# A change to a kernel

A Trainium2 kernel in raw Bass for eight cores. Each change is traced through the code before it is run; then its result is given, and at the end why.

## The inputs

From the reference program:

~~~python
D_MODEL = 1024
BATCH = 8
SEQ = 2048
DEPTH = 4
FOX_HEAD_DIM = 64
FOX_WIDTH = D_MODEL // 2
N_FOX_HEADS = FOX_WIDTH // FOX_HEAD_DIM
CONV_WIDTH = D_MODEL // 2
CONV_KERNEL = 3
N_MEM_HEADS = 4
MEM_HEAD_DIM = 128
MEM_WIDTH = N_MEM_HEADS * MEM_HEAD_DIM
MEM_TOKENS = 256
D_FF = -(-(8 * D_MODEL) // (3 * 256)) * 256
Q_BLOCK = 128
EPS = 1e-6
IN_SPLITS = (FOX_WIDTH, FOX_WIDTH, FOX_WIDTH, N_FOX_HEADS, CONV_WIDTH, CONV_WIDTH, CONV_WIDTH, D_MODEL, D_MODEL)
IN_WIDTH = sum(IN_SPLITS)
kernel_name = "fox_shortconv_gated_hybrid"
def setup_inputs(seed: int = 0) -> dict:
    key = jax.random.key(seed)
    ks = jax.random.split(key, 24)
    L, D = DEPTH, D_MODEL
    def w(k, shape, fan_in):
        return jax.random.normal(k, shape, jnp.float32) * (fan_in ** -0.5)
    def gain(k, shape):
        return 1.0 + 0.05 * jax.random.normal(k, shape, jnp.float32)
    return {
        "x": jax.random.normal(ks[0], (BATCH, SEQ, D), jnp.float32),
        "mem": jax.random.normal(ks[1], (BATCH, MEM_TOKENS, D), jnp.float32),
        "norm_mix": gain(ks[2], (L, D)),
        "w_in": w(ks[3], (L, D, IN_WIDTH), D),
        "b_f": 2.0 + 0.5 * jax.random.normal(ks[4], (L, N_FOX_HEADS), jnp.float32),
        "q_gain": gain(ks[5], (L, FOX_HEAD_DIM)),
        "k_gain": gain(ks[6], (L, FOX_HEAD_DIM)),
        "conv_w": w(ks[7], (L, CONV_KERNEL, CONV_WIDTH), CONV_KERNEL),
        "w_up_a": w(ks[8], (L, FOX_WIDTH, D), FOX_WIDTH),
        "w_up_b": w(ks[9], (L, CONV_WIDTH, D), CONV_WIDTH),
        "w_o": w(ks[10], (L, D, D), 2 * D),
        "norm_mem_q": gain(ks[11], (L, D)),
        "norm_mem_kv": gain(ks[12], (L, D)),
        "w_cq": w(ks[13], (L, D, MEM_WIDTH), D),
        "w_ckv": w(ks[14], (L, D, 2 * MEM_WIDTH), D),
        "cq_gain": gain(ks[15], (L, MEM_HEAD_DIM)),
        "ck_gain": gain(ks[16], (L, MEM_HEAD_DIM)),
        "w_co": w(ks[17], (L, MEM_WIDTH, D), MEM_WIDTH),
        "norm_ffn": gain(ks[18], (L, D)),
        "w_gu": w(ks[19], (L, D, 2 * D_FF), D),
        "w_down": w(ks[20], (L, D_FF, D), D_FF),
    }
~~~

## The kernel

This version passes the check below. Parts that the changes do not touch are left out, as marked.

~~~python
import numpy as np
import ml_dtypes
from contextlib import ExitStack
from dataclasses import dataclass
import concourse.bass as bass
import concourse.mybir as mybir
from concourse.bass_utils import run_bass_kernel_spmd
F32 = mybir.dt.float32
BF16 = mybir.dt.bfloat16
AF = mybir.ActivationFunctionType
ALU = mybir.AluOpType
D = 1024
T = 2048
DEPTH = 4
NB = 8
MEMT = 256
DFF = 2816
EPS = 1e-6
PV_GMIX, PV_GMQ, PV_GMKV, PV_GFFN = 0, 32, 64, 96
PV_QG, PV_KG, PV_CQG, PV_CKG = 128, 132, 136, 140
PV_CONV = 144
PV_BF = 192
PV_N = 196
PARTS = ((0, 11), (11, 11))
NW = 9
PANELS = {"qkv": (4, 3072, 3), "conv": (4, 3072, 3), "gate": (8, 3072, 3), "wo": (4, 2048, 2), "cq": (2, 2048, 2),
          "ck": (2, 2048, 2), "cv": (2, 2048, 2), "co": (2, 2048, 2), "gu": (22, 2048, 2), "down": (8, 2816, 3)}
def _host_consts():
    cb = np.zeros((128, 516), np.float32)
    cb[:64, :64] = 1.0 / 64
    cb[64:128, 64:128] = 1.0 / 64
    cb[:, 128:256] = 1.0 / 128
    cb[:, 256:384] = 1.0 / 1024
    cb[:, 384:512] = 1.0
    for g in range(4):
        for pr in range(4):
            for t in range(3):
                cb[32 * g + 3 * (2 * pr + g % 2) + t, 512 + pr] = -1.0
    return cb.astype(ml_dtypes.bfloat16)
# ... lines 40 to 57 left out
def _rows(w, kc):
    return w.reshape(DEPTH, kc, 128, w.shape[2]).transpose(0, 2, 1, 3)
# ... lines 60 to 63 left out
    def cols(w, starts, n):
        return np.concatenate([w[..., s:s + n] for s in starts], axis=-1).reshape(DEPTH, 128, -1)
# ... lines 66 to 81 left out
class Points:
    def __init__(self, nc, es):
        self.nc, self.es = nc, es
        self.sems, self.n, self.count_at = {}, {}, {}
    def mark(self, name, *key, by=1):
        if name not in self.sems:
            self.sems[name] = self.es.enter_context(self.nc.semaphore("s_" + name))
        self.n[name] = self.n.get(name, 0) + by
        self.count_at[(name,) + key] = self.n[name]
        return self.sems[name], by
    def restart(self):
        self.n = {}
class Inst:
    def then_inc(self, sem, by):
        return self
class Counting:
    def op(self, *args, **kw):
        return Inst()
# ... lines 100 to 102 left out
    def __init__(self, e, points):
        self.e, self.points, self.counting, self.come = e, points, isinstance(e, Counting), {}
    def wait_ge(self, name, *key):
        if self.counting:
            return
        v = self.points.count_at[(name,) + key]
        if self.come.get(name, 0) < v:
            self.e.wait_ge(self.points.sems[name], v)
            self.come[name] = v
    def free(self, place):
        for point in place[1]:
            self.wait_ge(*point)
        return place[0]
class Ring:
    def __init__(self, places, freed=None):
        self.places, self.i, self.freed = places, 0, {} if freed is None else freed
    def take(self, *free_at):
        p = self.places[self.i % len(self.places)]
        self.i += 1
        parts = p if isinstance(p, tuple) else (p,)
        before = []
        for q in parts:
            before += [point for point in self.freed.get(q, ()) if point not in before]
            self.freed[q] = free_at
        return parts[0], before
# ... lines 128 to 134 left out
    def __init__(self, add, order):
        self.add, self.order, self.next = add, order, 0
        self.busy, self.free_at = [False] * NW, [None] * NW
        self.cursor, self.at, self.used = 0, {}, []
# ... lines 139 to 154 left out
    def need(self, l, what, *a):
        key = (l, what) + a
        if key not in self.used:
            self.used.append(key)
        if not self.order:
            return 0
        assert key in self.at, ("no place for a panel before its use", key, self.busy, self.order[self.next])
        return self.at[key]
    def release(self, point, l, what, *a):
        if not self.order:
            return
        s = self.at.pop((l, what) + a)
        for q in range(s, s + PANELS[what][2]):
            self.busy[q], self.free_at[q] = False, point
        self.pump()
def plan(order=()):
    out = []
    bank_free = {}
    def add(kind, l, a, **res):
        out.append(Unit(kind, l, a, res))
    W = Weights(add, order)
    b8 = Ring(list(range(8)), bank_free)
# ... lines 177 to 180 left out
    xy = Ring([6, 7], bank_free)
    pj = [b8]
    obank, dbank = Ring([4], bank_free), Ring([5], bank_free)
    tiles = {}
    tmp, tr, tg, ty = Ring([0, 1, 2, 3], tiles), Ring([0, 1], tiles), Ring([2], tiles), Ring([3], tiles)
    sq, pt, psum, xb, raw = Ring([0, 1]), Ring([0, 1, 2, 3]), Ring([0, 1]), Ring([0, 1]), Ring([0, 1])
    def norm_a(l, w, tb):
        add("norm_a", l, (w, tb), p=[pt.take(("pe_nst", l, w, tb)) for _ in range(4)])
    def norm_b(l, w, tb, banks):
        add("norm_b", l, (w, tb), B=banks.take(("act_rl", l, w, tb)), t=tmp.take(("dve_u", l, w, tb, 7)))
    def f(l, tb):
        add("f", l, (tb,), B=pj[0].take(("act_fe", l, tb)), t=tmp.take(("dve_scan", l, tb)), c=tmp.take(("dve_ct", l, tb)),
            s=[psum.take((f"sp_ct{tb}", l)) for _ in range(2)])
    uses = {}
    def used_qkv(l, pr, point):
        uses[(l, pr)] = uses.get((l, pr), 0) + 1
        if uses[(l, pr)] == 12:
            W.release(point, l, "qkv", pr)
    def qk_a(l, pr, tb, which):
        add("qk_a", l, (pr, tb, which), w=W.need(l, "qkv", pr), B=pj[0].take(("dve_raw", l, pr, tb, which)),
            q=sq.take(("pe_qst", l, pr, tb, which)), x=raw.take(("dve_qk", l, pr, tb, which)))
        used_qkv(l, pr, ("pe_qk", l, pr, tb, which))
    def qk_b(l, pr, tb, which):
        add("qk_b", l, (pr, tb, which), B=pj[0].take(("act_qrsl", l, pr, tb, which)),
            t=tr.take(("dve_qk", l, pr, tb, which)))
    def v(l, pr, g):
        add("v", l, (pr, g), w=W.need(l, "qkv", pr), B=pj[0].take(("dve_v", l, pr, g)))
        used_qkv(l, pr, ("pe_v", l, pr, g))
    gs = {}
    def conv(l, c, tb, n):
        w = W.need(l, "conv", c)
        if n == 0:
            gs[0] = tg.take(("dve_cz", l, c, tb))
            add("conv", l, (c, tb, n), w=w, B=pj[0].take(("act_cc", l, c, tb)), g=gs[0])
        elif n == 1:
            gs[1], x = ty.take(("dve_cout", l, c, tb)), xb.take()[0]
            add("conv", l, (c, tb, n), w=w, B=pj[0].take(("dve_cz", l, c, tb)), g=gs[0], y=gs[1], x=(x, 1 - x))
        else:
            add("conv", l, (c, tb, n), w=w, B=pj[0].take(("dve_cout", l, c, tb)), y=gs[1])
            if tb == 3:
                W.release(("pe_conv", l, c, 3, 2), l, "conv", c)
    def score(l, pr, j, ii):
        add("score", l, (pr, j, ii), B=[spair.take(("act_exp", l, pr, j, ii, n)) for n in range(2)],
            p=[pt.take(("pe_sum" if ii >= 2 * j else "pe_pv", l, pr, j, ii), *([("dve_ps", l, pr, j, ii)] if j or ii else []))
               for _ in range(2)])
    def exp1(l, pr, j, ii):
        add("exp1", l, (pr, j, ii), s=psum.take(("pe_sum", l, pr, j, ii)) if j or ii else None)
    ob = {}
    def pv(l, pr, j, ii):
        if ii == 0:
            ob[0], ob[1] = obank.take(("dve_fin", l, pr, j)), dbank.take(("act_finl", l, pr, j))
        add("pv", l, (pr, j, ii), B=ob[0])
    def sums(l, pr, j, ii):
        add("sum", l, (pr, j, ii), B=ob[1])
    def fin(l, pr, j):
        add("fin", l, (pr, j), t=tr.take(("dve_fin", l, pr, j)))
    def proj(l, o, m, tb, w, banks):
        add("out", l, (o, m, tb), w=w, B=banks.take(("dve_res", l, o, m, tb)))
    def wo(l, tb):
        for m in range(8):
            proj(l, 0, m, tb, W.need(l, "wo", m // 2, tb // 2), b6)
            if tb % 2 == 1 and m % 2 == 1:
                W.release(("pe_out", l, 0, m, tb), l, "wo", m // 2, tb // 2)
    def co(l, tb, m0, m1):
        for m in range(m0, m1):
            proj(l, 1, m, tb, W.need(l, "co", m // 4, tb // 2), b6)
            if tb % 2 == 1 and m % 4 == 3:
                W.release(("pe_out", l, 1, m, tb), l, "co", m // 4, tb // 2)
    def down(l, part, tbs, again):
        for mp in range(4):
            w = W.need(l, "down", part * 4 + mp, again)
            for m in (2 * mp, 2 * mp + 1):
                for tb in tbs:
                    proj(l, 2 + part, m, tb, w, b8)
            W.release(("pe_out", l, 2 + part, m, tb), l, "down", part * 4 + mp, again)
            yield
    def ffn(l, c, tb, again, last):
        add("ffn", l, (c, tb), w=W.need(l, "gu", c, again), Bg=b8.take(("act_silu", l, c, tb)),
            Bu=b8.take(("dve_act", l, c, tb)), t=tmp.take(("dve_act", l, c, tb)))
        if last:
            W.release(("pe_ffn", l, c, tb), l, "gu", c, again)
# ... lines 262 to 279 left out
    def cqs(l, half):
        for n in range(half * 8, half * 8 + 9):
            if n < half * 8 + 8:
                h = n % 4
                add("mq1", l, (n,), w=W.need(l, "cq", h // 2, half), B=b6.take(("dve_mq", l, n)), q=sq.take(("pe_mqst", l, n)))
                if n % 8 == 5 or n % 8 == 7:
                    W.release(("pe_mq", l, n), l, "cq", h // 2, half)
            if n > half * 8:
                add("mq2", l, (n - 1,), B=b6.take(("act_mql", l, n - 1)), t=tmp.take(("dve_mq", l, n - 1)))
    def mq3(l, n):
        add("mq3", l, (n,), B=mpair.take(("act_mexp", l, n)), p=pt.take(("pe_mo", l, n)), s=psum.take(("pe_mo", l, n)))
    def mq4(l, n):
        add("mq4", l, (n,), Bo=b6.take(("dve_mo", l, n)), Bd=b6.take(("act_dnl", l, n)), t=tmp.take(("dve_mo", l, n)))
    def steps(l, half, others):
        for n in range(half * 8, half * 8 + 9):
            if n < half * 8 + 8:
                mq3(l, n)
            next(others, None)
            if n > half * 8:
                mq4(l, n - 1)
        for _ in others:
            pass
    def run(pieces, n=1):
        for _ in range(n):
            next(pieces, None)
    W.pump()
    for tb in range(4):
        add("xload", 0, (tb,))
    for l in range(DEPTH):
        add("first", l, ())
        def qkv(pr, tb):
            for w in (0, 1):
                qk_a(l, pr, tb, w)
            v(l, pr, tb)
            for w in (0, 1):
                qk_b(l, pr, tb, w)
        def convs(c, tb):
            for n in range(3):
                conv(l, c, tb, n)
        if l == 0:
            norm_a(l, 0, 0)
            norm_b(l, 0, 0, b8)
            f(l, 0)
            qkv(0, 0)
            norm_a(l, 0, 1)
            convs(0, 0)
            norm_b(l, 0, 1, b8)
            f(l, 1)
            qkv(0, 1)
            norm_a(l, 0, 2)
            convs(0, 1)
            norm_b(l, 0, 2, b8)
            norm_a(l, 0, 3)
        else:
            qkv(0, 0)
            f(l, 0)
            norm_b(l, 0, 2, b8)
            norm_a(l, 0, 3)
            qkv(0, 1)
            f(l, 1)
            convs(0, 0)
            convs(0, 1)
        norm_b(l, 0, 3, b8)
        qkv(0, 2)
        f(l, 2)
        qkv(0, 3)
        f(l, 3)
        pj[0] = xy
        rest = [(c, tb, n) for c in range(4) for tb in range(4) for n in range(3)][6:]
        def pieces(pr):
            for n in range(20):
                tb, d = n // 5, n % 5
                if pr == 3 or d > 2:
                    if rest:
                        conv(l, *rest.pop(0))
                    if pr < 3 and d == 3:
                        qk_b(l, pr + 1, tb, 1)
                elif d == 1:
                    v(l, pr + 1, tb)
                    qk_b(l, pr + 1, tb, 0)
                else:
                    qk_a(l, pr + 1, tb, d // 2)
                yield
        late, unsummed = [], []
        def values():
            pr, j, ii = late.pop(0)
            pv(l, pr, j, ii)
            unsummed.append((pr, j, ii))
            while len(unsummed) > (0 if ii >= 2 * j else 1):
                sums(l, *unsummed.pop(0))
            if ii == 2 * j + 1:
                fin(l, pr, j)
        for pr in range(4):
# ... lines 373 to 382 left out
        pj[0] = b8
        def gates_of(half):
            for m in range(8):
                w = W.need(l, "gate", m, half)
                for tb in (2 * half, 2 * half + 1):
                    add("gate", l, (m, tb), w=w, Bga=b6.take(("act_ga", l, m, tb)), Bua=b6.take(("dve_ma", l, m, tb)),
                        Bgb=b6.take(("act_gb", l, m, tb)), Bub=b6.take(("dve_mb", l, m, tb)),
                        ta=tmp.take(("dve_merge", l, m, tb)), tb=tmp.take(("dve_merge", l, m, tb)))
                    if tb % 2 == 1:
                        W.release(("pe_ub", l, m, tb), l, "gate", m, half)
                    yield
        kv = memkv(l)
        for n, _ in enumerate(gates_of(0)):
            if n >= 2:
                run(kv)
        for _ in kv:
# ... lines 399 to 409 left out
        def pairs(g):
            for n, _ in enumerate(g):
                if n % 3 != 1:
                    yield
# ... lines 414 to 425 left out
        def chunks(cs, tbs, again):
            for c in cs:
                for tb in tbs:
                    ffn6(l, c, tb, again, tb == tbs[-1])
                    yield
        def ffn6(l, c, tb, again, last):
            add("ffn", l, (c, tb), w=W.need(l, "gu", c, again), Bg=b6.take(("act_silu", l, c, tb)),
                Bu=b6.take(("dve_act", l, c, tb)), t=tmp.take(("dve_act", l, c, tb)))
            if last:
                W.release(("pe_ffn", l, c, tb), l, "gu", c, again)
# ... lines 436 to 439 left out
        def some(g, n):
            for _ in range(n):
                next(g)
                yield
# ... lines 444 to 451 left out
        for _ in e:
# ... lines 453 to 459 left out
        for _ in down(l, 0, (0, 1, 2, 3), 0):
# ... lines 461 to 464 left out
        for _ in down(l, 1, (0, 1), 0):
# ... lines 466 to 474 left out
        for _ in d:
# ... lines 476 to 481 left out
def build():
    nc = bass.Bass("TRN2", target_bir_lowering=False)
    x_d = nc.dram_tensor("x", [4, 128, 8, 512], F32, kind="ExternalInput").ap()
    mem_d = nc.dram_tensor("mem", [128, 8 * MEMT], F32, kind="ExternalInput").ap()
    cbf_d = nc.dram_tensor("cbf", [128, 516], BF16, kind="ExternalInput").ap()
    pv_d = nc.dram_tensor("pvec", [128, PV_N], F32, kind="ExternalInput").ap()
    wf_d = nc.dram_tensor("wf", [128, DEPTH * 64], F32, kind="ExternalInput").ap()
    W = {n: nc.dram_tensor(n, [DEPTH, k, 128, c], F32, kind="ExternalInput").ap() for n, (k, c, _) in PANELS.items()}
    out_d = nc.dram_tensor("out", [8, 4, 128, 512], F32, kind="ExternalOutput").ap()
    ct_d = nc.dram_tensor("ct", [DEPTH, 8, 3, T], BF16).ap()
    with ExitStack() as es:
        def sb(name, shape, dt):
            return es.enter_context(nc.sbuf_tensor(name, shape, dt))
        hT = sb("hT", [128, 8, T], F32)
        uT = sb("uT", [128, 8, T], BF16)
        KV = sb("KV", [128, 24576], BF16)
        WS = sb("WS", [128, NW * 1024], BF16)
        tmp = sb("tmp", [128, 4, 512], F32)
        PT = sb("PT", [128, 4, 2, 512], BF16)
        PS = sb("PS", [128, 2, 2, 512], BF16)
        sq = sb("sq", [128, 2, 512], BF16)
        L = sb("L", [128, 4, 8, 128], BF16)
        R = sb("R", [128, T], BF16)
        XB = sb("XB", [128, 2, 514], F32)
        raw = sb("raw", [128, 2, 512], F32)
# ... lines 507 to 512 left out
        ps = es.enter_context(nc.psum_tensor("ps", [128, 8, 512], F32))
        BD64, ONES128, ONESD, ONE1 = (cbf[:, 128 * i:128 * i + 128] for i in range(4))
        K = [KV[:, s * 2048:(s + 1) * 2048] for s in range(2)]
        V = [KV[:, 4096 + s * 2048:4096 + (s + 1) * 2048].rearrange("p (i c) -> p i c", c=128) for s in range(2)]
        MERGED = KV[:, 0:8192].rearrange("p (c t) -> p c t", c=8)
        QA = KV[:, 8192:16384].rearrange("p (c t) -> p c t", c=4)
        COUT = KV[:, 16384:24576].rearrange("p (c t) -> p c t", c=4)
        ACTT = KV[:, 0:22528].rearrange("p (c t) -> p c t", c=11)
        XBf = XB[:, :, :].rearrange("p a b -> p (a b)").bitcast(BF16)
        KMT = XBf[:, 0:1024].rearrange("p (h t) -> p h t", h=4)
        VM = XBf[:, 1024:2048].rearrange("p (i c) -> p i c", i=2)
        MRAW = PT[:, :, :, :].rearrange("p a b c -> p (a b c)").bitcast(F32).rearrange("p (k t) -> p k t", k=8)
        MEMNT = PS[:, :, :, :].rearrange("p a b c -> p (a b c)").rearrange("p (k t) -> p k t", k=8)
        ct3 = PS[:, :, :, :].rearrange("p a b c -> p (a b) c")
        def pcol(c):
            return pv[:, c:c + 1]
        def tbs(tb):
            return slice(tb * 512, (tb + 1) * 512)
        def panel(w, cols, off, kc, n):
            return WS[:, w * 1024:w * 1024 + cols].rearrange("p (k n) -> p k n", k=kc)[:, :, off:off + n]
        pts = Points(nc, es)
        mark = pts.mark
        units = plan()
        loads, qbank = {}, {}
        LAST = (3, 3, 7)
        def tensor_program(pe):
            def proj(b, wv, rhs, nk, u_of, *done):
                for k in range(nk):
                    if u_of is not None:
                        pe.wait_ge("dve_u", *u_of, k)
                    i = pe.e.matmul(ps[:, b, :], lhsT=wv[:, k, :], rhs=rhs(k), start=k == 0, stop=k == nk - 1)
                i.then_inc(*mark(*done))
            def loaded(w):
                pe.wait_ge(f"dma_w{w}", *loads[w])
            for u in units:
# ... lines 548 to 550 left out
                elif k == "norm_b":
                    w, tb = a
                    b = pe.free(r["B"])
                    for n in range(4):
                        pe.wait_ge("dve_nsum", l, w, tb, n // 2)
                        i = pe.e.matmul(ps[:, b, :], lhsT=ONESD, rhs=PT[:, normp[(l, w, tb)][n // 2 * 2], n % 2, :], start=n == 0,
                                        stop=n == 3)
                    i.then_inc(*mark("pe_nst", l, w, tb))
                elif k == "f":
                    tb, = a
                    b = pe.free(r["B"])
                    pe.wait_ge("dma_wf")
                    for c in range(8):
                        pe.wait_ge("dve_u", l, 0, tb, c)
                        i = pe.e.matmul(ps[0:8, b, :], lhsT=wf[:, l, c, :], rhs=uT[:, c, tbs(tb)], start=c == 0, stop=c == 7)
                    i.then_inc(*mark("pe_f", l, tb))
# ... lines 567 to 757 left out
        def scalar_program(act):
            def fn(out, in_, func, *done, **kw):
                act.e.activation(out=out, in_=in_, func=func, **kw).then_inc(*mark(*done))
            def rsqrt(t, b, n, *name):
                fn(t, ps[:, b, 0:n], AF.Ln, name[0] + "l", *name[1:], bias=pv2[:, 12:13], scale=1.0)
                act.wait_ge(name[0] + "l", *name[1:])
                fn(t, t, AF.Exp, name[0], *name[1:], scale=-0.5)
            act.wait_ge("dve_pv2")
            for u in units:
                k, l, a, r = u.kind, u.l, u.a, u.r
                if k == "norm_a":
                    w, tb = a
                    normp[(l,) + a] = [p[0] for p in r["p"]]
                    for q in range(4):
# ... lines 772 to 775 left out
                            act.wait_ge("dve_res", l - 1, 3, 2 * q + 1, tb)
                        else:
                            act.wait_ge("dve_res", l, w - 1, 2 * q + 1, tb)
                        fn(PT[:, p, :, :], hT[:, 2 * q:2 * q + 2, tbs(tb)], AF.Square, "act_nsq", l, w, tb, q)
                elif k == "norm_b":
                    w, tb = a
                    t = act.free(r["t"])
                    act.wait_ge("pe_nst", l, w, tb)
                    rsqrt(tmp[:, t, :], r["B"][0], 512, "act_r", l, w, tb)
                elif k == "f":
# ... lines 786 to 788 left out
                    fn(t, ps[0:8, r["B"][0], :], AF.Exp, "act_fe", l, tb, bias=pv2[0:8, 8 + l:9 + l], scale=-1.0)
                    act.wait_ge("act_fe", l, tb)
                    fn(t, t, AF.Ln, "act_fl", l, tb, bias=pv2[0:8, 13:14], scale=1.0)
                elif k == "qk_a":
# ... lines 793 to 885 left out
        def vector_program(dve):
# ... lines 887 to 896 left out
            for u in units:
                k, l, a, r = u.kind, u.l, u.a, u.r
                if k == "norm_a":
                    w, tb = a
                    p = [q[0] for q in r["p"]]
                    for n in range(2):
                        dve.wait_ge("act_nsq", l, w, tb, 2 * n + 1)
                        dve.e.tensor_tensor(out=PT[:, p[2 * n], :, :], in0=PT[:, p[2 * n], :, :], in1=PT[:, p[2 * n + 1], :, :],
                                            op=ALU.add).then_inc(*mark("dve_nsum", l, w, tb, n))
                elif k == "norm_b":
                    w, tb = a
                    base = (PV_GMIX, PV_GMQ, PV_GFFN)[w] + l * 8
                    if w == 0 and l:
# ... lines 910 to 912 left out
                    elif w == 2:
                        dve.wait_ge("pe_mq", l, tb * 4 + 3)
                    dve.wait_ge("act_r", l, w, tb)
                    for c in range(8):
                        dve.e.scalar_tensor_tensor(out=uT[:, c, tbs(tb)], in0=hT[:, c, tbs(tb)], scalar=pcol(base + c),
                                                   in1=tmp[:, r["t"][0], :], op0=ALU.mult, op1=ALU.mult
                                                   ).then_inc(*mark("dve_u", l, w, tb, c))
                elif k == "f":
                    tb, = a
                    t, c = tmp[0:8, r["t"][0], :], tmp[0:8, dve.free(r["c"]), :]
                    dve.wait_ge("act_fl", l, tb)
                    if tb:
                        dve.wait_ge("dve_carry", l, tb - 1)
                    dve.e.tensor_tensor_scan(out=c, data0=t, data1=t, initial=0.0 if tb == 0 else sm[0:8, tb - 1:tb],
                                             op0=ALU.add, op1=ALU.max).then_inc(*mark("dve_scan", l, tb))
                    dve.wait_ge("dve_scan", l, tb)
                    if tb < 3:
                        dve.e.tensor_copy(out=sm[0:8, tb:tb + 1], in_=c[:, 511:512]).then_inc(*mark("dve_carry", l, tb))
                        dve.wait_ge("dve_carry", l, tb)
                    for s in r["s"]:
                        dve.free(s)
                    for n in range(3):
                        dve.e.tensor_copy(out=ct3[0:8, n, :], in_=c).then_inc(
                            *(mark("dve_ct", l, tb) if n == 2 else mark("dve_ctn", l, tb, n)))
                        if n < 2:
                            dve.wait_ge("dve_ctn", l, tb, n)
                            dve.e.tensor_tensor(out=c, in0=c, in1=ct3[0:8, n, :], op=ALU.subtract).then_inc(*mark("dve_cf", l, tb, n))
                            dve.wait_ge("dve_cf", l, tb, n)
                elif k == "qk_a":
                    rtile[(l,) + a] = dve.free(r["x"])
                    dve.wait_ge("pe_qk", l, *a)
                    dve.e.tensor_copy(out=raw[:, r["x"][0], :], in_=ps[:, r["B"][0], :]).then_inc(*mark("dve_raw", l, *a))
                elif k == "qk_b":
                    pr, tb, which = a
                    if l:
                        dve.wait_ge("pe_out", l - 1, 3, 7, 3)
                    if which == 1 and pr > 1:
                        dve.wait_ge("pe_s", l, pr - 2, 3, 7, 1)
                    dst = QA[:, pr, tbs(tb)] if which == 0 else K[pr % 2][:, tbs(tb)]
                    dve.wait_ge("act_qrs", l, *a)
# ... lines 953 to 956 left out
                elif k == "v":
                    pr, g = a
                    if l:
                        dve.wait_ge("pe_out", l - 1, 3, 7, 3)
                    if pr > 1:
                        dve.wait_ge("pe_pv", l, pr - 2, 3, 7)
                    dve.wait_ge("pe_v", l, pr, g)
                    dve.e.tensor_copy(out=V[pr % 2][:, 4 * g:4 * g + 4, :],
                                      in_=ps[:, r["B"][0], :].rearrange("p (a b) -> p a b", b=128)).then_inc(*mark("dve_v", l, pr, g))
                elif k == "exp1" and r["s"] is not None:
# ... lines 967 to 969 left out
                    c0 = 128 * (2 * ii + 1 - 4 * j) if diag else 0
                    dve.wait_ge("pool_mask" if diag else "act_exp", l, *a, 1)
                    dve.e.tensor_tensor(out=PS[:, s, :, c0:512], in0=PT[:, p[0], :, c0:512], in1=PT[:, p[1], :, c0:512],
                                        op=ALU.add).then_inc(*mark("dve_ps", l, *a))
# ... lines 974 to 978 left out
                elif k == "conv":
                    c, tb, n = a
                    w0, w1, w2 = (pcol(PV_CONV + (l * 3 + i) * 4 + c) for i in range(3))
                    if n == 1:
                        x, before = r["x"]
                        if l:
                            dve.wait_ge("pe_mo", l - 1, 15)
                            dve.wait_ge("pe_out", l - 1, 3, 7, 3)
                        if tb == 0:
                            dve.e.memset(ap=XB[:, x, 0:2], constant=0.0).then_inc(*mark("dve_xb0", l, c, tb))
                        else:
                            dve.wait_ge("dve_cz", l, c, tb - 1)
                            dve.e.tensor_copy(out=XB[:, x, 0:2], in_=XB[:, before, 512:514]).then_inc(*mark("dve_xb0", l, c, tb))
                        dve.wait_ge("act_cc", l, c, tb)
                        dve.wait_ge("pe_conv", l, *a)
                        dve.e.tensor_tensor(out=XB[:, x, 2:514], in0=ps[:, r["B"][0], :], in1=tmp[:, r["g"][0], :],
                                            op=ALU.mult).then_inc(*mark("dve_cz", l, c, tb))
                        y = tmp[:, dve.free(r["y"]), :]
                        dve.wait_ge("dve_xb0", l, c, tb)
                        dve.wait_ge("dve_cz", l, c, tb)
                        dve.e.tensor_scalar(out=y, in0=XB[:, x, 0:512], scalar1=w0, scalar2=None,
                                            op0=ALU.mult).then_inc(*mark("dve_y", l, c, tb, 0))
                        dve.wait_ge("dve_y", l, c, tb, 0)
                        dve.e.scalar_tensor_tensor(out=y, in0=XB[:, x, 1:513], scalar=w1, in1=y, op0=ALU.mult,
                                                   op1=ALU.add).then_inc(*mark("dve_y", l, c, tb, 1))
                        dve.wait_ge("dve_y", l, c, tb, 1)
                        dve.e.scalar_tensor_tensor(out=y, in0=XB[:, x, 2:514], scalar=w2, in1=y, op0=ALU.mult,
                                                   op1=ALU.add).then_inc(*mark("dve_y", l, c, tb, 2))
                    elif n == 2:
                        dve.wait_ge("dve_y", l, c, tb, 2)
                        dve.wait_ge("pe_conv", l, *a)
                        dve.e.tensor_tensor(out=COUT[:, c, tbs(tb)], in0=ps[:, r["B"][0], :], in1=tmp[:, r["y"][0], :],
                                            op=ALU.mult).then_inc(*mark("dve_cout", l, c, tb))
                elif k == "gate":
                    m, tb = a
# ... lines 1014 to 1022 left out
                    else:
                        dve.wait_ge("pe_out", l, 0, 7, 1)
                    dve.wait_ge("dve_ma", l, m, tb)
                    dve.wait_ge("dve_mb", l, m, tb)
# ... lines 1027 to 1033 left out
                    dve.e.tensor_tensor(out=hT[:, m, tbs(tb)], in0=ps[:, r["B"][0], :], in1=hT[:, m, tbs(tb)],
                                        op=ALU.add).then_inc(*mark("dve_res", l, o, m, tb))
# ... lines 1036 to 1082 left out
        def gpsimd_program(pool):
            pool.e.dma_start(out=wf[:, :, :, :].rearrange("p l k n -> p (l k n)"), in_=wf_d[:, :]).then_inc(*mark("dma_wf", by=16))
            pool.wait_ge("sp_x02")
            for u in units:
                k, l, a, r = u.kind, u.l, u.a, u.r
                if k == "load":
                    w, before = r["w"]
                    for point in before:
                        pool.wait_ge(*point)
                    cols = PANELS[a[0]][1]
                    pool.e.dma_start(out=WS[:, w * 1024:w * 1024 + cols], in_=W[a[0]][l, a[1]], max_dma_last_dim=2048
                                     ).then_inc(*mark(f"dma_w{w}", l, *a, by=16))
                elif k == "qk_a":
                    x = raw[:, r["x"][0], :]
                    q = pool.free(r["q"])
                    pool.wait_ge("dve_raw", l, *a)
                    pool.e.tensor_tensor(out=sq[:, q, :], in0=x, in1=x, op=ALU.mult).then_inc(*mark("pool_qsq", l, *a))
                elif k == "exp1":
                    pr, j, ii = a
                    if ii >= 2 * j:
                        for n in range(2):
                            c0 = 128 * (2 * ii + n - 4 * j)
                            pm = PT[:, ptile[(l,) + a][n], :, c0:c0 + 128]
                            pool.wait_ge("act_exp", l, *a, n)
                            pool.e.affine_select(out=pm, in_=pm, pattern=[[0, 2], [1, 128]], compare_op=ALU.is_ge, fill=0.0,
                                                 base=0, channel_multiplier=-1).then_inc(*mark("pool_mask", l, *a, n))
        def sync_program(sp):
            for dst, src in ((cbf, cbf_d), (pv, pv_d)):
                sp.e.dma_start(out=dst[:, :], in_=src[:, :]).then_inc(*mark("sp_const", by=16))
            for u in units:
                k, l, a, r = u.kind, u.l, u.a, u.r
                if k == "xload":
                    tb, = a
                    if tb in (1, 2):
                        sp.wait_ge(f"dma_w{(0, 3)[tb - 1]}", 0, ("qkv", "conv")[tb - 1], 0)
                    for q in range(4):
                        sp.e.dma_start(out=hT[:, 2 * q:2 * q + 2, tbs(tb)], in_=x_d[tb, :, 2 * q:2 * q + 2, :]
                                       ).then_inc(*mark(f"sp_x{tb}{q}", by=16))
                elif k == "f":
                    tb, = a
                    sp.wait_ge("dve_ct", l, tb)
                    sp.e.dma_start(out=ct_d[l, :, :, tbs(tb)], in_=ct3[0:8, 0:3, :]).then_inc(*mark(f"sp_ct{tb}", l, by=16))
                    sp.wait_ge(f"sp_ct{tb}", l)
                    if l:
                        sp.wait_ge("pe_s", l - 1, *LAST, 1)
                    sp.wait_ge("dve_L")
                    sp.wait_ge("dve_R")
                    for g in range(4):
                        rows = ct_d[l].rearrange("h t n -> (h t) n")
                        sp.e.dma_start(out=R[32 * g:32 * g + 24, tbs(tb)], in_=rows[:, tbs(tb)]).then_inc(*mark(f"sp_lr{tb}", l, by=16))
                        for pr in range(4):
                            keys = ct_d[l, 2 * pr + g % 2, :, tbs(tb)].rearrange("t (i two s) -> t i two s", two=2, s=128)
                            sp.e.dma_start(out=L[32 * g + 24:32 * g + 27, pr, 2 * tb:2 * tb + 2, :], in_=keys[:, :, g // 2, :]
                                           ).then_inc(*mark(f"sp_lr{tb}", l, by=16))
                elif k == "memr" or (k == "memn" and l):
                    sp.wait_ge("pe_sum", l, *LAST)
                    sp.e.dma_start(out=PT[:, :, :, :].rearrange("p a b c -> p (a b c)").bitcast(F32), in_=mem_d[:, :]
                                   ).then_inc(*mark("sp_mem", l, by=16))
# ... lines 1141 to 1145 left out
        qsq, ptile, pstile, mtile, normp, sbank, rtile = {}, {}, {}, {}, {}, {}, {}
# ... lines 1147 to 1150 left out
        block = es.enter_context(nc.Block())
# ... lines 1152 to 1157 left out
def make_in_maps(inputs):
    ws = _host_panels({n: np.asarray(v, dtype=np.float32) for n, v in inputs.items()})
    cbf, pvec = _host_consts(), _host_pvec(inputs)
    x, mem = np.asarray(inputs["x"], np.float32), np.asarray(inputs["mem"], np.float32)
    maps = []
    for b in range(x.shape[0]):
        m = {"x": np.ascontiguousarray(x[b].reshape(4, 512, 8, 128).transpose(0, 3, 2, 1)),
             "mem": np.ascontiguousarray(mem[b].reshape(MEMT, 8, 128).transpose(2, 1, 0)).reshape(128, 8 * MEMT),
             "cbf": cbf, "pvec": pvec}
        m.update(ws)
        maps.append(m)
    return maps
def kernel(**inputs):
    inputs = {k: np.asarray(v) for k, v in inputs.items()}
    nc = build()
    maps = make_in_maps(inputs)
    res = run_bass_kernel_spmd(nc, maps, core_ids=list(range(NB)))
    out = np.stack([np.asarray(r["out"], dtype=np.float32).transpose(1, 3, 0, 2).reshape(T, D) for r in res.results], axis=0)
    return out
~~~

## The check

Each version is built for the chip and then run in the instruction-level simulator with its race detector on. The run must end, and the outputs must be finite and agree with the reference within bounds. A version can fail by a data race, a semaphore race, a deadlock, NaN or inf, wrong values, a read of memory that it has not written, or a refusal by the build. The simulator fills memory that was never written with NaN and refuses most reads of bytes that still belong to an earlier tile. The race detector takes semaphore waits and drains, with what follows from them, as order. Queue order serves between TensorE's matmuls and transposes, except in the row-tile case below; on another engine it does not order a compute instruction's write after an earlier compute instruction's read, whatever the distance. It also counts as data races, when nothing orders them, two engines on one PSUM bank and 32-partition quadrant, reads included; two matmuls from different row tiles of one tiling mode into one bank and quadrant; and two Pool instructions in which different Q7 cores both read or both write the same 16 partitions, the cores being counted from each operand's start partition. A wait on an engine's compute instruction covers its earlier compute instructions. Most reads of SBUF or PSUM bytes last written under another tensor's name are refused, padding included.

## Change 1, to the kernel above

~~~diff
--- before.py
+++ after.py
@@ -183,14 +183,22 @@
     obank, dbank = Ring([4], bank_free), Ring([5], bank_free)
     tiles = {}
     tmp, tr, tg, ty = Ring([0, 1, 2, 3], tiles), Ring([0, 1], tiles), Ring([2], tiles), Ring([3], tiles)
-    sq, pt, psum, xb, raw = Ring([0, 1]), Ring([0, 1, 2, 3]), Ring([0, 1]), Ring([0, 1]), Ring([0, 1])
+    npt = Ring([4, 5, 6, 7])
+    sq, pt, psum, raw = Ring([0, 1]), Ring([0, 1, 2, 3]), Ring([0, 1]), Ring([0, 1])
+    nt = {}
     def norm_a(l, w, tb):
-        add("norm_a", l, (w, tb), p=[pt.take(("pe_nst", l, w, tb)) for _ in range(4)])
-    def norm_b(l, w, tb, banks):
-        add("norm_b", l, (w, tb), B=banks.take(("act_rl", l, w, tb)), t=tmp.take(("dve_u", l, w, tb, 7)))
+        tiles_of = npt if w == 0 and tb > 1 else pt
+        add("norm_a", l, (w, tb), p=[tiles_of.take(("pe_nst", l, w, tb)) for _ in range(4)])
+    def norm_b(l, w, tb, banks, parts=1):
+        nt[(w, tb)] = (tmp if parts == 1 else tg).take(("dve_u", l, w, tb, 7))
+        add("norm_b", l, (w, tb), B=banks.take(("act_rl", l, w, tb)), t=nt[(w, tb)])
+        if parts == 1:
+            norm_u(l, w, tb, 0, 1)
+    def norm_u(l, w, tb, part, parts):
+        n = 8 // parts
+        add("norm_u", l, (w, tb), t=nt[(w, tb)], c=range(part * n, part * n + n))
     def f(l, tb):
-        add("f", l, (tb,), B=pj[0].take(("act_fe", l, tb)), t=tmp.take(("dve_scan", l, tb)), c=tmp.take(("dve_ct", l, tb)),
-            s=[psum.take((f"sp_ct{tb}", l)) for _ in range(2)])
+        add("f", l, (tb,), B=pj[0].take(("act_fe", l, tb)), t=tmp.take(("dve_scan", l, tb)), c=tmp.take(("pool_ct", l, tb)))
     uses = {}
     def used_qkv(l, pr, point):
         uses[(l, pr)] = uses.get((l, pr), 0) + 1
@@ -213,8 +221,8 @@
             gs[0] = tg.take(("dve_cz", l, c, tb))
             add("conv", l, (c, tb, n), w=w, B=pj[0].take(("act_cc", l, c, tb)), g=gs[0])
         elif n == 1:
-            gs[1], x = ty.take(("dve_cout", l, c, tb)), xb.take()[0]
-            add("conv", l, (c, tb, n), w=w, B=pj[0].take(("dve_cz", l, c, tb)), g=gs[0], y=gs[1], x=(x, 1 - x))
+            gs[1] = ty.take(("dve_cout", l, c, tb))
+            add("conv", l, (c, tb, n), w=w, B=pj[0].take(("dve_cz", l, c, tb)), g=gs[0], y=gs[1])
         else:
             add("conv", l, (c, tb, n), w=w, B=pj[0].take(("dve_cout", l, c, tb)), y=gs[1])
             if tb == 3:
@@ -307,10 +315,11 @@
         add("xload", 0, (tb,))
     for l in range(DEPTH):
         add("first", l, ())
-        def qkv(pr, tb):
+        def qkv_a(pr, tb):
             for w in (0, 1):
                 qk_a(l, pr, tb, w)
             v(l, pr, tb)
+        def qkv_b(pr, tb):
             for w in (0, 1):
                 qk_b(l, pr, tb, w)
         def convs(c, tb):
@@ -319,46 +328,76 @@
         if l == 0:
             norm_a(l, 0, 0)
             norm_b(l, 0, 0, b8)
+            qkv_a(0, 0)
             f(l, 0)
-            qkv(0, 0)
             norm_a(l, 0, 1)
+            qkv_b(0, 0)
             convs(0, 0)
             norm_b(l, 0, 1, b8)
+            convs(1, 0)
+            qkv_a(0, 1)
             f(l, 1)
-            qkv(0, 1)
             norm_a(l, 0, 2)
+            qkv_b(0, 1)
             convs(0, 1)
             norm_b(l, 0, 2, b8)
+            convs(1, 1)
             norm_a(l, 0, 3)
+            rest = [(0, 2), (0, 3), (1, 2), (1, 3)] + [(c, tb) for c in (2, 3) for tb in range(4)]
         else:
-            qkv(0, 0)
+            qkv_a(0, 0)
             f(l, 0)
-            norm_b(l, 0, 2, b8)
+            norm_b(l, 0, 2, b8, 2)
+            qkv_b(0, 0)
+            norm_u(l, 0, 2, 0, 2)
+            qkv_a(0, 1)
+            norm_u(l, 0, 2, 1, 2)
             norm_a(l, 0, 3)
-            qkv(0, 1)
             f(l, 1)
+            qkv_b(0, 1)
             convs(0, 0)
-            convs(0, 1)
-        norm_b(l, 0, 3, b8)
-        qkv(0, 2)
-        f(l, 2)
-        qkv(0, 3)
-        f(l, 3)
+            rest = [(c, tb) for c in range(4) for tb in range(4)][1:]
+        rest = [x + (n,) for x in rest for n in range(3)]
         pj[0] = xy
-        rest = [(c, tb, n) for c in range(4) for tb in range(4) for n in range(3)][6:]
+        owed = []
+        def piece(kind, *a):
+            if kind == "conv":
+                conv(l, *a)
+            elif kind == "f":
+                f(l, *a)
+            elif kind == "v":
+                v(l, *a)
+            else:
+                qk_a(l, *a)
+            for b in owed:
+                qk_b(l, *b)
+            owed[:] = [a] if kind == "qk" else []
+        def block(pr, tb):
+            return [("qk", pr, tb, 0), ("v", pr, tb), ("qk", pr, tb, 1)]
+        def some_conv(n):
+            taken, rest[:] = rest[:n], rest[n:]
+            return [("conv",) + x for x in taken]
+        def spread(xs, ys):
+            n, m = len(xs), len(ys)
+            return [x for _, x in sorted([((i + .5) / n, x) for i, x in enumerate(xs)] + [((i + .4) / m, y) for i, y in enumerate(ys)])]
         def pieces(pr):
+            if pr == 0:
+                ps = block(0, 2) + [("f", 2)] + some_conv(3) + block(0, 3) + [("f", 3)] + some_conv(3)
+                for tb in range(4):
+                    ps += block(1, tb)
+            elif pr < 3:
+                ps = spread([x for tb in range(4) for x in block(pr + 1, tb)], some_conv(len(rest) // (5 - pr) if l else 6))
+            else:
+                ps = some_conv(len(rest))
+            done = 0
             for n in range(20):
-                tb, d = n // 5, n % 5
-                if pr == 3 or d > 2:
-                    if rest:
-                        conv(l, *rest.pop(0))
-                    if pr < 3 and d == 3:
-                        qk_b(l, pr + 1, tb, 1)
-                elif d == 1:
-                    v(l, pr + 1, tb)
-                    qk_b(l, pr + 1, tb, 0)
-                else:
-                    qk_a(l, pr + 1, tb, d // 2)
+                if pr == 0 and n == 1:
+                    norm_b(l, 0, 3, xy, 2)
+                if pr == 0 and n in (1, 2):
+                    norm_u(l, 0, 3, n - 1, 2)
+                while done < len(ps) and done * 20 < (n + 1) * len(ps):
+                    piece(*ps[done])
+                    done += 1
                 yield
         late, unsummed = [], []
         def values():
@@ -523,7 +562,8 @@
         VM = XBf[:, 1024:2048].rearrange("p (i c) -> p i c", i=2)
         MRAW = PT[:, :, :, :].rearrange("p a b c -> p (a b c)").bitcast(F32).rearrange("p (k t) -> p k t", k=8)
         MEMNT = PS[:, :, :, :].rearrange("p a b c -> p (a b c)").rearrange("p (k t) -> p k t", k=8)
-        ct3 = PS[:, :, :, :].rearrange("p a b c -> p (a b) c")
+        ct3 = COUT[:, 3, 512:2048].rearrange("p (n t) -> p n t", n=3)
+        NT = [PT[:, i, :, :] for i in range(4)] + [KV[:, c:c + 1024].rearrange("p (a b) -> p a b", a=2) for c in (2048, 3072, 6144, 7168)]
         def pcol(c):
             return pv[:, c:c + 1]
         def tbs(tb):
@@ -553,7 +593,7 @@
                     b = pe.free(r["B"])
                     for n in range(4):
                         pe.wait_ge("dve_nsum", l, w, tb, n // 2)
-                        i = pe.e.matmul(ps[:, b, :], lhsT=ONESD, rhs=PT[:, normp[(l, w, tb)][n // 2 * 2], n % 2, :], start=n == 0,
+                        i = pe.e.matmul(ps[:, b, :], lhsT=ONESD, rhs=NT[normp[(l, w, tb)][n // 2 * 2]][:, n % 2, :], start=n == 0,
                                         stop=n == 3)
                     i.then_inc(*mark("pe_nst", l, w, tb))
                 elif k == "f":
@@ -776,7 +816,9 @@
                             act.wait_ge("dve_res", l - 1, 3, 2 * q + 1, tb)
                         else:
                             act.wait_ge("dve_res", l, w - 1, 2 * q + 1, tb)
-                        fn(PT[:, p, :, :], hT[:, 2 * q:2 * q + 2, tbs(tb)], AF.Square, "act_nsq", l, w, tb, q)
+                        if l and p > 3:
+                            act.wait_ge("pe_out", l - 1, 3, 7, 3)
+                        fn(NT[p], hT[:, 2 * q:2 * q + 2, tbs(tb)], AF.Square, "act_nsq", l, w, tb, q)
                 elif k == "norm_b":
                     w, tb = a
                     t = act.free(r["t"])
@@ -901,9 +943,9 @@
                     p = [q[0] for q in r["p"]]
                     for n in range(2):
                         dve.wait_ge("act_nsq", l, w, tb, 2 * n + 1)
-                        dve.e.tensor_tensor(out=PT[:, p[2 * n], :, :], in0=PT[:, p[2 * n], :, :], in1=PT[:, p[2 * n + 1], :, :],
+                        dve.e.tensor_tensor(out=NT[p[2 * n]], in0=NT[p[2 * n]], in1=NT[p[2 * n + 1]],
                                             op=ALU.add).then_inc(*mark("dve_nsum", l, w, tb, n))
-                elif k == "norm_b":
+                elif k == "norm_u":
                     w, tb = a
                     base = (PV_GMIX, PV_GMQ, PV_GFFN)[w] + l * 8
                     if w == 0 and l:
@@ -913,7 +955,7 @@
                     elif w == 2:
                         dve.wait_ge("pe_mq", l, tb * 4 + 3)
                     dve.wait_ge("act_r", l, w, tb)
-                    for c in range(8):
+                    for c in r["c"]:
                         dve.e.scalar_tensor_tensor(out=uT[:, c, tbs(tb)], in0=hT[:, c, tbs(tb)], scalar=pcol(base + c),
                                                    in1=tmp[:, r["t"][0], :], op0=ALU.mult, op1=ALU.mult
                                                    ).then_inc(*mark("dve_u", l, w, tb, c))
@@ -928,16 +970,6 @@
                     dve.wait_ge("dve_scan", l, tb)
                     if tb < 3:
                         dve.e.tensor_copy(out=sm[0:8, tb:tb + 1], in_=c[:, 511:512]).then_inc(*mark("dve_carry", l, tb))
-                        dve.wait_ge("dve_carry", l, tb)
-                    for s in r["s"]:
-                        dve.free(s)
-                    for n in range(3):
-                        dve.e.tensor_copy(out=ct3[0:8, n, :], in_=c).then_inc(
-                            *(mark("dve_ct", l, tb) if n == 2 else mark("dve_ctn", l, tb, n)))
-                        if n < 2:
-                            dve.wait_ge("dve_ctn", l, tb, n)
-                            dve.e.tensor_tensor(out=c, in0=c, in1=ct3[0:8, n, :], op=ALU.subtract).then_inc(*mark("dve_cf", l, tb, n))
-                            dve.wait_ge("dve_cf", l, tb, n)
                 elif k == "qk_a":
                     rtile[(l,) + a] = dve.free(r["x"])
                     dve.wait_ge("pe_qk", l, *a)
@@ -946,6 +978,8 @@
                     pr, tb, which = a
                     if l:
                         dve.wait_ge("pe_out", l - 1, 3, 7, 3)
+                    if pr == 1:
+                        dve.wait_ge("pe_nst", l, 0, 3)
                     if which == 1 and pr > 1:
                         dve.wait_ge("pe_s", l, pr - 2, 3, 7, 1)
                     dst = QA[:, pr, tbs(tb)] if which == 0 else K[pr % 2][:, tbs(tb)]
@@ -958,6 +992,8 @@
                     pr, g = a
                     if l:
                         dve.wait_ge("pe_out", l - 1, 3, 7, 3)
+                    if pr == 1:
+                        dve.wait_ge("pe_nst", l, 0, 3)
                     if pr > 1:
                         dve.wait_ge("pe_pv", l, pr - 2, 3, 7)
                     dve.wait_ge("pe_v", l, pr, g)
@@ -980,15 +1016,16 @@
                     c, tb, n = a
                     w0, w1, w2 = (pcol(PV_CONV + (l * 3 + i) * 4 + c) for i in range(3))
                     if n == 1:
-                        x, before = r["x"]
+                        x = c % 2
                         if l:
                             dve.wait_ge("pe_mo", l - 1, 15)
                             dve.wait_ge("pe_out", l - 1, 3, 7, 3)
                         if tb == 0:
                             dve.e.memset(ap=XB[:, x, 0:2], constant=0.0).then_inc(*mark("dve_xb0", l, c, tb))
                         else:
-                            dve.wait_ge("dve_cz", l, c, tb - 1)
-                            dve.e.tensor_copy(out=XB[:, x, 0:2], in_=XB[:, before, 512:514]).then_inc(*mark("dve_xb0", l, c, tb))
+                            dve.wait_ge("dve_y", l, c, tb - 1, 2)
+                            dve.e.tensor_copy(out=XB[:, x, 0:2], in_=XB[:, x, 512:514]).then_inc(*mark("dve_xb0", l, c, tb))
+                        dve.wait_ge("dve_xb0", l, c, tb)
                         dve.wait_ge("act_cc", l, c, tb)
                         dve.wait_ge("pe_conv", l, *a)
                         dve.e.tensor_tensor(out=XB[:, x, 2:514], in0=ps[:, r["B"][0], :], in1=tmp[:, r["g"][0], :],
@@ -1007,6 +1044,8 @@
                     elif n == 2:
                         dve.wait_ge("dve_y", l, c, tb, 2)
                         dve.wait_ge("pe_conv", l, *a)
+                        if c == 3:
+                            dve.wait_ge("sp_ct3", l)
                         dve.e.tensor_tensor(out=COUT[:, c, tbs(tb)], in0=ps[:, r["B"][0], :], in1=tmp[:, r["y"][0], :],
                                             op=ALU.mult).then_inc(*mark("dve_cout", l, c, tb))
                 elif k == "gate":
@@ -1092,6 +1131,23 @@
                     cols = PANELS[a[0]][1]
                     pool.e.dma_start(out=WS[:, w * 1024:w * 1024 + cols], in_=W[a[0]][l, a[1]], max_dma_last_dim=2048
                                      ).then_inc(*mark(f"dma_w{w}", l, *a, by=16))
+                elif k == "f":
+                    tb, = a
+                    c = tmp[0:8, r["c"][0], :]
+                    pool.wait_ge("dve_scan", l, tb)
+                    if tb < 3:
+                        pool.wait_ge("dve_carry", l, tb)
+                    if tb:
+                        pool.wait_ge(f"sp_ct{tb - 1}", l)
+                    elif l:
+                        pool.wait_ge("pe_out", l - 1, 3, 7, 3)
+                    for n in range(3):
+                        pool.e.tensor_copy(out=ct3[0:8, n, :], in_=c).then_inc(
+                            *(mark("pool_ct", l, tb) if n == 2 else mark("pool_ctn", l, tb, n)))
+                        if n < 2:
+                            pool.wait_ge("pool_ctn", l, tb, n)
+                            pool.e.tensor_tensor(out=c, in0=c, in1=ct3[0:8, n, :], op=ALU.subtract).then_inc(*mark("pool_cf", l, tb, n))
+                            pool.wait_ge("pool_cf", l, tb, n)
                 elif k == "qk_a":
                     x = raw[:, r["x"][0], :]
                     q = pool.free(r["q"])
@@ -1114,14 +1170,14 @@
                 if k == "xload":
                     tb, = a
                     if tb in (1, 2):
-                        sp.wait_ge(f"dma_w{(0, 3)[tb - 1]}", 0, ("qkv", "conv")[tb - 1], 0)
+                        sp.wait_ge(f"dma_w{(0, 6)[tb - 1]}", 0, ("qkv", "conv")[tb - 1], tb - 1)
                     for q in range(4):
                         sp.e.dma_start(out=hT[:, 2 * q:2 * q + 2, tbs(tb)], in_=x_d[tb, :, 2 * q:2 * q + 2, :]
                                        ).then_inc(*mark(f"sp_x{tb}{q}", by=16))
                 elif k == "f":
                     tb, = a
-                    sp.wait_ge("dve_ct", l, tb)
-                    sp.e.dma_start(out=ct_d[l, :, :, tbs(tb)], in_=ct3[0:8, 0:3, :]).then_inc(*mark(f"sp_ct{tb}", l, by=16))
+                    sp.wait_ge("pool_ct", l, tb)
+                    sp.e.dma_start(out=ct_d[l, :, :, tbs(tb)], in_=ct3[0:8, :, :]).then_inc(*mark(f"sp_ct{tb}", l, by=16))
                     sp.wait_ge(f"sp_ct{tb}", l)
                     if l:
                         sp.wait_ge("pe_s", l - 1, *LAST, 1)
~~~

### Trace

**1. The diff in order.**
- Ring hunk: adds `npt` (tiles 4–7), drops `xb`, adds `norm_u`, lets `norm_b` take slot 2 through `tg`. `f` loses its two `psum` tiles, and its `c` is freed by `pool_ct`.
- conv planning: drops the XB pair.
- Unit order: splits `qkv` into `qkv_a` and `qkv_b`, moves tb 2 and 3 of pair 0 into `pieces(0)`, adds `owed` and `spread`.
- build: `ct3` becomes COUT chunk 3, columns 512–2047. `NT` adds four KV tiles.
- PE, ACT and DVE norm code uses `NT`; DVE gets `norm_u`.
- DVE `f` loses the three-term split; Pool gains it.
- `qk_b` and `v` wait for `pe_nst` at pair 1. conv uses `x = c % 2`, and at c = 3 it waits for `sp_ct3`.
- Sync: the xload wait moves to `dma_w6`; `f` waits for `pool_ct`.

**2. NT addresses.** The four KV starts 2048, 3072, 6144 and 7168, 1024 wide, are exactly K[1] (2048–4095) and V[1] (6144–8191). Pair 0 writes K[0] and V[0] (0–2047 and 4096–6143), so it is disjoint from them. Could pair 1 overwrite a tile still in use? DVE has `if pr == 1: dve.wait_ge("pe_nst", l, 0, 3)` in both `qk_b` and `v`. `pe_nst` follows both `dve_nsum` counts, which follow all four squares, so readers and writers are covered.

**3. NT against the previous layer.** The same bytes are ACTT chunks 1 and 3. ACT waits for `pe_out(l-1,3,7,3)` when `l and p > 3`. Does that wait close a cycle? `norm_a(l,0,2)` is planned in unseen lines at the end of layer l-1. Its q = 3 square already needs `dve_res(l-1,3,7,2)`, and `down` emits m = 7 tb 2 and tb 3 with no yield between. Unless those hidden lines break that pattern, the unit comes after the last projection and the new wait points backward. Tile reuse between tb 2 and tb 3 goes through `npt`'s `pe_nst` point.

**4. Slot 2 with a split norm.** `norm_b(..., 2)` takes slot 2 until `dve_u` 7, which is counted in the second `norm_u`. A taker of slot 2 in between would wait on a later unit.
- l > 0, tb 2: between lie `qkv_b(0,0)` (`tr`: slots 0 and 1) and `qkv_a(0,1)` (none).
- tb 3: `pieces(0)` has 3+1+3+3+1+3+12 = 26 entries. At n = 0 done reaches 2. At n = 1 come `norm_b`, the first half, and done 3. At n = 2 the second half comes first, then entry 3, `f(2)`. So both `tmp.take` calls of `f` follow `dve_u` 7, and no conv is open.

**5. Availability of tb 2 and 3 in pair 0.** With 2+4+6+8 = 20 score steps, j = 2 starts at step 6 and j = 3 at step 12. After n = 3 done is 6, past `f(2)` and the owed `qk_b(0,2,1)`. At n = 5 done is 8, so `qk(0,3,0)` follows both norm halves. After n = 11 done is 16, past `f(3)` and its owed key. The waits in `score` and the loop at lines 373 to 382 are left out, so whether they wait per j is unseen; `sp_lr{tb}` has one semaphore per block.

**6. The owed tail.** `pieces(0)` ends with `qk(1,3,1)`, whose `qk_b` is emitted by the first entry of `pieces(1)`; that key block is wanted only at j = 3. For `pieces(2)` the last key entry sits at 11.5/12, after the last conv. `pieces(3)` has 18 convs in layer 0 and 20 later (45−6−9−10), so the tail is flushed there too.

**7. Weight places.** Layer 0 first uses qkv 0, conv 0, conv 1: three places each, at 0, 3 and 6. The xload key `dma_w6, 0, "conv", 1` therefore exists. qkv 0 gets its twelfth use at entry 9; qkv 1 is wanted at entry 14. conv 0 ends at entry 13 and makes room for qkv 2. In later layers qkv 1 ends at entry 25. `pump` is left out, so wrapping of places in later layers is not decided here.

**8. Pool's `f`.** `ct3` occupies KV 23040–24575, above ACTT's end at 22528. Operands are partitions 0–7 in SBUF, so one Q7 core; Pool touches no PSUM. Pool waits for `dve_scan` and, for tb 0–2, `dve_carry`, before changing c. Each copy is followed by a `pool_ctn` wait, each subtraction by `pool_cf`. As the Trainium skill's GPSIMD page says, successive Pool instructions are no barrier, but here every dependence has its semaphore. Float32 and bf16 inputs to a Pool `tensor_tensor`: no page forbids the mix.

**9. Lifetime of ct3.** tb 1–3 wait for `sp_ct{tb-1}`, so the store has read the old block. At tb 0 of a later layer `pe_out(l-1,3,7,3)` lies after the gate's reading of COUT. Does conv c = 3 destroy the tb 3 block? `dve.wait_ge("sp_ct3", l)` precedes its write, and `sp_ct3` follows `pool_ct` and, through Pool, the earlier blocks. `f(3)` is planned in `pieces(0)`, before any c = 3 conv, so no cycle.

**10. Waits lost with the removed block.** `dve.free(s)` carried `pe_mo` of the previous layer for PS. `exp1` now inherits those points itself from `psum.take`; its own code is partly left out. The next scan still waits for `dve_carry(l, tb-1)`, and rewriting `sm` follows `dve_scan` of the new layer, which covers the earlier reading scan. Reuse of c goes to `pool_ct`, counted at the last copy, which follows both subtractions.

**11. XB by parity.** convs(0,0), convs(1,0), convs(0,1) keep separate halves, so halos survive interleaving. The copy of 512:514 waits for `dve_y(l,c,tb-1,2)`. The product then waits for `dve_xb0`, so it cannot overwrite 512:514 before the copy has read it. The memset for c = 2 follows c = 0's tb 3, whose n = 2 unit already made DVE wait for its last `dve_y`. Layer crossing keeps `pe_mo` and `pe_out`.

**12. Other rings.** `raw` and `sq` have two places; each `qkv_a` takes two and its `qkv_b` comes before the next. Banks 6 and 7 share `bank_free` with `b8`, so the switch carries the old points. `ty` stays unclaimed by `tmp` between conv n = 1 and n = 2, since `f` lies at entries 3 and 10 and convs at 4–6 and 11–13. `spread` ties cannot arise with 6, 9 or 10 convs.

**13. Weighing.** No printed line gives a failure. The riskiest new access is the norm squares in K[1]/V[1], closed by the `pe_out` wait before and the `pe_nst` wait after. What remains is a deadlock if unseen score waits cover all of pair 0, or a build assertion over weight places. The forecast is a pass.

Verdict before the run: it passes the check (chance of passing: 77 in 100).

### Result

The version passed the check. It also gave the right result on a Trainium2 chip.

## Why change 1 passed

A near version deadlocked:

~~~text
DeadlockException: Deadlock detected!
simulate(): machine quiescent with 5 timeline(s) still parked — deadlock:
  Core 0: DVE waits for an instruction of its own.
  Core 0: DVE is stuck at I-8860 (EventSemaphore, just before kernel.py:1036): s_dve_u (Sem171) is 30 and must be >= 32. DVE I-8870 (TensorScalarPtr, kernel.py:959) would add 1, but comes 10 instructions after this wait, on the same engine; 353 more instructions would add to it.
[cut]
~~~

From that version to this one:

~~~diff
--- before.py
+++ after.py
@@ -191,5 +191,5 @@
         add("norm_a", l, (w, tb), p=[tiles_of.take(("pe_nst", l, w, tb)) for _ in range(4)])
     def norm_b(l, w, tb, banks, parts=1):
-        nt[(w, tb)] = tmp.take(("dve_u", l, w, tb, 7))
+        nt[(w, tb)] = (tmp if parts == 1 else tg).take(("dve_u", l, w, tb, 7))
         add("norm_b", l, (w, tb), B=banks.take(("act_rl", l, w, tb)), t=nt[(w, tb)])
         if parts == 1:
@@ -352,7 +352,7 @@
             norm_u(l, 0, 2, 0, 2)
             qkv_a(0, 1)
+            norm_u(l, 0, 2, 1, 2)
             norm_a(l, 0, 3)
             f(l, 1)
-            norm_u(l, 0, 2, 1, 2)
             qkv_b(0, 1)
             convs(0, 0)
@@ -393,7 +393,7 @@
             for n in range(20):
                 if pr == 0 and n == 1:
-                    norm_b(l, 0, 3, xy, 4)
-                if pr == 0 and 1 <= n < 5:
-                    norm_u(l, 0, 3, n - 1, 4)
+                    norm_b(l, 0, 3, xy, 2)
+                if pr == 0 and n in (1, 2):
+                    norm_u(l, 0, 3, n - 1, 2)
                 while done < len(ps) and done * 20 < (n + 1) * len(ps):
                     piece(*ps[done])
~~~

The riskiest place is a norm tile that stays held across two `norm_u` units while other units are emitted in between. Here `norm_b` with `parts=2` takes slot 2 through `tg`. For tb 3 the halves run at n = 1 and n = 2, before entry 4, the first conv unit that claims that slot.

The near version shows what this prevents. Counting `tmp.take` calls in layer 0 gives slot 0 for tb 0, slots 1 and 2 for `f(0)`, slot 3 for tb 1, slots 0 and 1 for `f(1)`, slot 2 for tb 2, slot 3 for tb 3. Its four parts are planned at n = 1 to 4, after which `dve_u` would stand at 26, 28, 30 and 32; the fourth never ran.

At n = 3 entries 4 and 5 are emitted. Entry 5 is conv n == 1, whose `y` is slot 3 through `ty`, so `dve.free(r["y"])` waited for 32 at count 30. The message agrees: the count is 30 where 32 is needed, and the next increment comes 10 instructions later on DVE itself. Counted from the diff's hunk headers (the repair keeps the line numbers), kernel.py:959 is the `scalar_tensor_tensor` of `norm_u` and kernel.py:1036 is the `tensor_scalar` that follows `dve.free(r["y"])`, so that conv is the site.

The deciding rule comes from the code and the message: DVE executes its units in planned order, so a wait on its own later increment never ends.

The trace in hindsight. Step 4 decided it: it asked who takes the held slot between the two halves and placed both halves before entry 4. Its counts recompute: 26 entries, done 2, 3 and 4 after n = 0, 1 and 2. Steps 5 and 6 recompute as well, with done 6, 8 and 16, and 18 or 20 convs left.

Step 8 overstates one detail: only the first two copies on Pool are followed by a `pool_ctn` wait; the third marks `pool_ct`, and no Pool wait follows it or is needed there. Steps 3, 5 and 7 leaned on left-out lines (the end of the layer's plan, the score waits, `pump`). The pass settles their doubts about deadlock and weight places for this version. Step 8's doubt about mixed dtypes on Pool is settled by the simulator and by the chip run.

To carry over. When a change splits a unit so that a temporary slot stays held until a later unit on the same engine, run the slot ring by hand and check that no unit emitted between the parts makes that engine wait for the slot's release.
